# A change to a kernel

A Trainium2 kernel in raw Bass. Each change is traced through the code before it is run; then its result is given, and at the end why.

## The inputs

From the reference program:

~~~python
D_MODEL = 1024
BATCH = 1
SEQ = 1024
DEPTH = 1
CHUNK = 64
EPS = 1e-6
GDN_HEADS = 8
GDN_DK = 64
GDN_DV = 64
CONV_K = 4
GDN_QK = GDN_HEADS * GDN_DK
GDN_V = GDN_HEADS * GDN_DV
GDN_CONV_W = 2 * GDN_QK + GDN_V
FOX_HEADS = 8
FOX_DH = 64
FOX_W = FOX_HEADS * FOX_DH
Q_BLOCK = 128
N_BRANCH = 2
SPLIT_SIZES = (GDN_CONV_W, GDN_V, GDN_HEADS, GDN_HEADS,
               FOX_W, FOX_W, FOX_W, FOX_W, FOX_HEADS,
               N_BRANCH * D_MODEL)
D_IN = sum(SPLIT_SIZES)
kernel_name = "hybrid_gdn_fox_gated_merge"
_drawn_inputs = setup_inputs
def setup_inputs(seed: int = 0) -> dict:
    key = jax.random.key(seed)
    ks = jax.random.split(key, 20)
    f32 = jnp.float32
    nrm = lambda k, shape, scale: jax.random.normal(k, shape, f32) * scale
    gain = lambda k, shape: 1.0 + 0.02 * jax.random.normal(k, shape, f32)
    dt = jnp.exp(jax.random.uniform(ks[5], (DEPTH, GDN_HEADS), f32,
                                    math_log(0.001), math_log(0.1)))
    return {
        'x': jax.random.normal(ks[0], (BATCH, SEQ, D_MODEL), f32),
        'norm_w': gain(ks[1], (DEPTH, D_MODEL)),
        'w_in': nrm(ks[2], (DEPTH, D_MODEL, D_IN), D_MODEL ** -0.5),
        'gate_b': nrm(ks[3], (DEPTH, N_BRANCH * D_MODEL), 0.02),
        'conv_w': nrm(ks[4], (DEPTH, CONV_K, GDN_CONV_W), CONV_K ** -0.5),
        'a_log': jnp.log(jax.random.uniform(ks[6], (DEPTH, GDN_HEADS), f32, 1.0, 16.0)),
        'dt_bias': dt + jnp.log(-jnp.expm1(-dt)),
        'gdn_norm_w': gain(ks[7], (DEPTH, GDN_DV)),
        'f_bias': 2.0 + 0.1 * jax.random.normal(ks[8], (DEPTH, FOX_HEADS), f32),
        'fox_qn_w': gain(ks[9], (DEPTH, FOX_DH)),
        'fox_kn_w': gain(ks[10], (DEPTH, FOX_DH)),
        'fox_on_w': gain(ks[11], (DEPTH, FOX_DH)),
        'w_up_gdn': nrm(ks[12], (DEPTH, GDN_V, D_MODEL), GDN_V ** -0.5),
        'w_up_fox': nrm(ks[13], (DEPTH, FOX_W, D_MODEL), FOX_W ** -0.5),
        'w_out': nrm(ks[14], (DEPTH, D_MODEL, D_MODEL), D_MODEL ** -0.5),
        'final_norm_w': gain(ks[15], (D_MODEL,)),
    }
def setup_inputs(seed=0):
    import zlib
    import numpy as np
    out = dict(_drawn_inputs(seed))
    spreads = {}
    factors = {'norm_w': 3.235,
     'gate_b': 8.0,
     'gdn_norm_w': 8.0,
     'f_bias': 3.153,
     'fox_qn_w': 8.0,
     'fox_kn_w': 8.0,
     'fox_on_w': 8.0,
     'final_norm_w': 2.86}
    for name, (base, spread) in spreads.items():
        noise = np.random.default_rng([zlib.crc32(name.encode()), seed]).standard_normal(out[name].shape)
        drawn = base * np.exp(spread * noise) if base else spread * noise
        out[name] = __import__('jax').numpy.asarray(drawn.astype(out[name].dtype))
    for name, factor in factors.items():
        out[name] = (out[name] * factor).astype(out[name].dtype)
    return out
~~~

## The kernel

This version passes the check below. Parts that the changes do not touch are left out, as marked.

~~~python
import math
from contextlib import ExitStack
import concourse.bass as bass
from concourse import mybir
F32 = mybir.dt.float32
F32R = mybir.dt.float32r
I32 = mybir.dt.int32
ALU = mybir.AluOpType
ACT = mybir.ActivationFunctionType
ds = bass.ds
P = 128
HALF = 512
# ... lines 13 to 16 left out
C = 64
LN_SCALE = -0.5 * math.log(64.0)
def program(nc, x, norm_w, w_in, gate_b, conv_w, a_log, dt_bias, gdn_norm_w, f_bias,
# ... lines 20 to 24 left out
    PAIRS = H // 2
# ... lines 26 to 28 left out
    COL_Z = QKV
    COL_B = COL_Z + HW
    COL_A = COL_B + H
    COL_FOX = COL_A + H
    COL_F = COL_FOX + 4 * HW
    COL_GATE = COL_F + H
    QKV_T = QKV // P
    N_GDN = QKV_T + PAIRS
    N_FOX = 4 * PAIRS
    assert S == 2 * HALF and NT == 8 and KT == 8 and PAIRS == 4 and QKV_T == 12
    w_view = w_in[0].rearrange("(k p) n -> p k n", p=P)
    up_view = [w_up_gdn[0].rearrange("(k p) n -> p k n", p=P), w_up_fox[0].rearrange("(k p) n -> p k n", p=P)]
    rows_dram = nc.dram_tensor("rows_scratch", [3, H, S], F32, kind="Internal").ap()
    y_dram = nc.dram_tensor("y_scratch", [PAIRS * P, S], F32, kind="Internal").ap()
    m_dram = nc.dram_tensor("m_scratch", [D, S], F32, kind="Internal").ap()
    fox_dram = nc.dram_tensor("fox_scratch", [(N_FOX + PAIRS) * P, S], F32, kind="Internal").ap()
    ln_dram = nc.dram_tensor("ln_scratch", [2, H, S], F32, kind="Internal").ap()
    er_dram = nc.dram_tensor("er_scratch", [H, S], F32, kind="Internal").ap()
    fr_dram = nc.dram_tensor("fr_scratch", [PAIRS, 2, 2, S], F32, kind="Internal").ap()
    kk_dram = nc.dram_tensor("kk_scratch", [P, C, C], F32, kind="Internal").ap()
    ee_dram = nc.dram_tensor("ee_scratch", [P, C, C], F32, kind="Internal").ap()
    tt_dram = nc.dram_tensor("tt_scratch", [P, C, C], F32, kind="Internal").ap()
    kk_tile = kk_dram.rearrange("(h t c) j i -> t (c j) h i", h=H, c=2)
    ee_heads = ee_dram.rearrange("(b a x) j i -> b a j x i", b=2, a=PAIRS)
    tt_chunk = tt_dram.rearrange("(b a x) j i -> b x j a i", b=2, a=PAIRS)
    ctx = ExitStack()
    with ctx:
        def sem(name):
            return ctx.enter_context(nc.semaphore(name))
        def sb(name, shape, dt=F32, where=ctx):
            return where.enter_context(nc.sbuf_tensor(name, shape, dt))
        pj = ctx.enter_context(nc.psum_tensor("pj", [P, 2, HALF], F32))
        pa = ctx.enter_context(nc.psum_tensor("pa", [P, 2, HALF], F32))
        pb = ctx.enter_context(nc.psum_tensor("pb", [P, 2, HALF], F32))
        pc = ctx.enter_context(nc.psum_tensor("pc", [P, 2, HALF], F32))
        h_hi = sb("h_hi", [P, KT, S], F32R)
        h_lo = sb("h_lo", [P, KT, S], F32R)
        w_raw = sb("w_raw", [P, 2, KT, P])
# ... lines 67 to 72 stand in the diff
        eps_t = vecs[:, 0:1]
        gdn_nw = vecs[:, 1:2]
        fox_nw = {"q": vecs[:, 2:3], "k": vecs[:, 3:4], "o": vecs[:, 4:5]}
        sgn, bias_raw, bias_s, alog_raw, coef = (vecs[:, 5 + n:6 + n] for n in range(5))
        sel = sb("sel", [P, 32])
        tmp = sb("tmp", [P, S])
        consts_loaded = sem("consts_loaded")
        w_loaded = [sem("w_loaded0"), sem("w_loaded1")]
        w_hi_done = sem("w_hi_done")
        w_ready = sem("w_ready")
        pj_done = sem("pj_done")
        pj_free = sem("pj_free")
        SMALL_DMAS = 3
        def load_w(sp, m, col, slot):
            if not (isinstance(m, int) and m < 2):
                sp.wait_ge(w_ready, m - 1)
            sp.dma_start(w_raw[:, slot], w_view[:, :, ds(col, P)]).then_inc(w_loaded[slot], 16)
        def loads_of(m2, slot):
            return 16 * (m2 + 1) + (16 * (SMALL_DMAS - 1) if slot == 0 else 0)
        def split_hi(act, m, m2, slot):
            act.wait_ge(w_loaded[slot], loads_of(m2, slot))
            if not (isinstance(m, int) and m < 2):
                act.wait_ge(pj_done, 2 * (m - 1))
            nc.scalar.activation(w_hi[:, slot], w_raw[:, slot], ACT.Copy).then_inc(w_hi_done, 1)
        def split_lo(dve, m, slot):
            dve.wait_ge(w_hi_done, m + 1)
            nc.vector.tensor_tensor(w_lo[:, slot], w_raw[:, slot], w_hi[:, slot].bitcast(F32),
                                    ALU.subtract).then_inc(w_ready, 1)
        def project(pe, n, slot, half, k, banks=2):
            if k == 0:
                if half == 0:
                    pe.wait_ge(w_ready, n + 1)
                pe.wait_ge(pj_free, 2 * n + half + 3 - banks)
            o = pj[:, half * (banks - 1)]
            cols = slice(HALF * half, HALF * half + HALF)
            nc.tensor.matmul(o, w_hi[:, slot, k], h_hi[:, k, cols], start=(k == 0), stop=False)
            nc.tensor.matmul(o, w_hi[:, slot, k], h_lo[:, k, cols], start=False, stop=False)
            last = nc.tensor.matmul(o, w_lo[:, slot, k], h_hi[:, k, cols], start=False, stop=(k == KT - 1))
            if k == KT - 1:
                last.then_inc(pj_done, 1)
        outer = ctx.enter_context(ExitStack())
        with ExitStack() as same_place:
            qkv_r = sb("qkv_r", [P, QKV_T, S], F32R, where=same_place)
        qkv = sb("qkv", [P, QKV_T, S], where=outer)
        zg = sb("zg", [P, PAIRS, S], where=outer)
        st = outer.enter_context(ExitStack())
        big = sb("big", [P, C * C], where=st)
        att = sb("att", [P, C * C], where=st)
        xc = sb("xc", [P, CONV - 1 + S], where=st)
        ebuf = sb("ebuf", [P, S], where=st)
        rows_in = sb("rows_in", [P, P], where=st)
        stat = sb("stat", [P, NT], where=st)
        mq = sb("mq", [P, 4, C], where=st)
        rr = sb("rr", [P, 3, C], where=st)
        tokq = sb("tokq", [P, 3, C], where=st)
        tok3 = sb("tok3", [P, 4, 2 * NT, PAIRS], where=st)
# ... lines 129 to 135 stand in the diff
        xt, xs, nw_bc = qkv[:, 0:NT], qkv[:, NT:NT + 4], ebuf[:, :]
        u_row, e_row, sp_row, keep_row = (big[:, S * n:S * n + S] for n in range(4))
        crow = att[:, 0:S]
        k_sq = zg[:, :, :]
        q_sq = att[:, :].rearrange("p (a s) -> p a s", a=PAIRS)
        kk_st = att[:, :].rearrange("p (a s) -> p a s", a=PAIRS)[:, 2:4]
        lnrow = tmp[:, :]
        fst = xc[:, CONV - 1:].rearrange("p (a s) -> p a s", a=2)
        tm = zg[:, :, :].rearrange("p a (j i) -> p (a j) i", i=C)
        dk = big[:, :].rearrange("p (j i) -> p j i", i=C)
        de = att[:, :].rearrange("p (j i) -> p j i", i=C)
        ktail = big[:, :].rearrange("p (x a d) -> p x a d", x=2 * NT, a=PAIRS)
        at = att[:, :].rearrange("p (x a i) -> p x a i", x=2 * NT, a=PAIRS)
        tinv = tmp[:, :].rearrange("p (n c a i) -> p n c a i", n=2, c=2, a=PAIRS)
        from_keys = mq[:, :, :]
        zeroed = sem("zeroed")
        masks = sem("masks")
        x_loaded = [sem(f"x_loaded{t}") for t in range(NT)]
        nw_loaded = sem("nw_loaded")
        rstd_step = sem("rstd_step")
        xs_done = sem("xs_done")
        x_turned = sem("x_turned")
        h_hi_done = sem("h_hi_done")
        h_done = sem("h_done")
        vec_step = sem("vec_step")
        row_act = sem("row_act")
        row_dve = sem("row_dve")
        rows_stored = sem("rows_stored")
        conv_step = sem("conv_step")
        exp_done = sem("exp_done")
        silu_step = sem("silu_step")
        sq_done = sem("sq_done")
        ssq_mm = sem("ssq_mm")
        ln_done = sem("ln_done")
        ln_stored = sem("ln_stored")
        mq_loaded = sem("mq_loaded")
        r_done = sem("r_done")
        tokq_done = sem("tokq_done")
        tok_mm = sem("tok_mm")
# ... lines 175 to 230 left out
        SUBS = C - 2
# ... lines 232 to 242 left out
        def tok_cols(t):
            return slice(P * t, P * t + P)
        def half_rows(n):
            return slice(DH * n, DH * n + DH)
        def chunk_cols(x):
            return slice(C * x, C * x + C)
# ... lines 249 to 252 left out
        def o_banks(t):
            return pc if t % 2 == 0 else pa
# ... lines 255 to 258 left out
        with nc.Block() as block:
            @block.sync
            def _(sp):
# ... lines 262 to 290 left out
                def store_kk(g):
                    sp.wait_ge(kk_out, g + 1)
                    for t2 in range(2):
                        src = kk_st[:, g % 2, HALF * t2:HALF * t2 + HALF].rearrange("p (h i) -> p h i", i=C)
# ... lines 295 to 305 left out
                for n, src in enumerate((rows_dram[0], rows_dram[1], ln_dram[0])):
                    sp.dma_start(mq[:, n], src.rearrange("h (n i) -> (h n) i", i=C)).then_inc(mq_loaded, 16)
# ... lines 308 to 320 left out
                sp.dma_start(mq[:, 3], ln_dram[1].rearrange("h (n i) -> (h n) i", i=C)).then_inc(mq_loaded, 16)
# ... lines 322 to 324 left out
                sp.dma_start(er_dram.rearrange("h (n i) -> (h n) i", i=C), tokq[:, 0]).then_inc(er_stored, 16)
# ... lines 326 to 334 left out
                def load_er(t):
# ... lines 336 to 339 left out
                    for b in range(2):
                        sp.dma_start(er_slot(t)[half_rows(b)],
                                     er_dram[PAIRS * b:PAIRS * b + PAIRS, tok_cols(t)].partition_broadcast(DH)
# ... lines 343 to 383 left out
            def _(pool):
# ... lines 385 to 394 left out
                link(nc.gpsimd.memset(blk_ones[:, :], 0.0))
                link(nc.gpsimd.memset(blk_ones[0:DH, 0:DH], 1.0))
                link(nc.gpsimd.memset(blk_ones[DH:P, DH:P], 1.0))
# ... lines 398 to 400 left out
                def keep_lower(buf, made, keep):
                    for part in range(2):
                        rows = buf[:, 32 * part:32 * part + 32]
                        pool.wait_ge(made, part + 1)
                        nc.gpsimd.affine_select(rows, rows, pattern=[[-1, 32], [1, C]], base=-32 * part, channel_multiplier=0,
# ... lines 406 to 408 left out
                for t in range(NT):
                    pool.wait_ge(o_out, 3 * t + 3)
                    nc.gpsimd.tensor_tensor(vt_r[:, :, tok_cols(t)], vt[:, :, tok_cols(t)], kt_r[:, :, tok_cols(t)].bitcast(F32),
                                            ALU.subtract).then_inc(pool_part, 1)
            @block.scalar
            def _(act):
# ... lines 415 to 428 left out
                def high(t):
                    for b in range(2):
                        act.wait_ge(x_turned, 2 * t + b + 1)
                        nc.scalar.activation(h_hi[:, 4 * b:4 * b + 4, P * t:P * t + P],
                                             turn_banks[t % 2][:, b].rearrange("p (k c) -> p k c", c=P), ACT.Copy).then_inc(h_hi_done, 1)
# ... lines 434 to 440 left out
                nc.scalar.activation(w_hi[:, 0, :, 0:ROWS], w_raw[:, 0, :, 0:ROWS], ACT.Copy).then_inc(w_hi_done, 1)
# ... lines 442 to 452 left out
                def take_rows(half):
                    act.wait_ge(pj_done, 2 * half + 1)
                    nc.scalar.activation(u_row[0:ROWS, HALF * half:HALF * half + HALF], (pj, pc)[half][0:ROWS, 0], ACT.Identity,
                                         bias=bias_s[0:ROWS], scale=sgn[0:ROWS]).then_inc(pj_free, 1)
                def take_half(half, psum, count):
                    act.wait_ge(pj_done, count)
                    nc.scalar.activation(xc[:, CONV - 1 + HALF * half:CONV - 1 + HALF * half + HALF],
                                         psum, ACT.Copy).then_inc(pj_free, 1)
# ... lines 461 to 465 left out
                take_half(1, pc[:, 1], 4)
# ... lines 467 to 479 left out
                def take_spill(n, half):
# ... lines 481 to 487 left out
                    nc.scalar.activation(stage, pj[:, half], ACT.Copy).then_inc(pj_free, 1)
# ... lines 489 to 491 left out
                def silu_act(n):
                    act.wait_ge(conv_step, CONV * n)
                    act.wait_ge(silu_step, 2 * (n - 1))
                    nc.scalar.activation(ebuf[:, :], qkv[:, TILE_M[n]], ACT.Exp, scale=-1.0).then_inc(exp_done, 1)
                    if n < N_CONV:
                        take_half(0, pj[:, 0], 2 * n + 3)
                    else:
                        take_spill(N_Z, 0)
                    act.wait_ge(silu_step, 2 * (n - 1) + 1)
                    nc.scalar.activation(ebuf[:, :], ebuf[:, :], ACT.Ln).then_inc(exp_done, 1)
                    act.wait_ge(exp_done, 3 * (n - 1) + 2)
                    nc.scalar.activation(ebuf[:, :], ebuf[:, :], ACT.Exp, scale=-1.0).then_inc(exp_done, 1)
                def squares(n):
                    act.wait_ge(silu_step, 2 * n)
                    src, dst = (kt, k_sq) if n <= PAIRS else (qt, q_sq)
                    if n == PAIRS + 1:
                        act.wait_ge(rows_stored, 48)
                    if n == PAIRS + 3:
                        act.wait_ge(kk_stored[0], 64)
                        act.wait_ge(kk_stored[1], 64)
                    p = (n - 1) % PAIRS
                    nc.scalar.activation(dst[:, p], src[:, p], ACT.Square).then_inc(sq_done, 1)
                def log_sums(n):
                    act.wait_ge(ssq_mm, n + 1)
                    if n:
                        act.wait_ge(ln_stored, 32)
                    nc.scalar.activation(lnrow, pa[:, :, :].rearrange("p a s -> p (a s)"), ACT.Ln, bias=eps_t).then_inc(ln_done, 1)
                def take_kk(g):
                    act.wait_ge(kk_mm, g + 1)
                    if g < 2:
                        act.wait_ge(rows_stored, 48)
                    else:
                        act.wait_ge(kk_stored[g % 2], 32)
                    src = pb if g % 2 == 0 else pc
                    nc.scalar.activation(kk_st[:, g % 2].rearrange("p (t b x) -> p b t x", t=2, b=2),
                                         src[:, :, :].rearrange("p b (t x) -> p b t x", t=2), ACT.Copy).then_inc(kk_out, 1)
                def exp_wide(buf, before, done):
                    for part in range(2):
                        act.wait_ge(pool_part, before + part + 1)
# ... lines 531 to 537 stand in the diff
                        squares(n - 1)
                    if n == 2 * PAIRS + 1:
                        squares(n - 2)
                        squares(n - 1)
                    if n == 6:
                        log_sums(0)
                        take_kk(0)
                        take_kk(1)
                    if n == 7:
                        take_kk(2)
                        take_kk(3)
                    if n == 8:
                        act.wait_ge(r_done, 3)
                        nc.scalar.activation(tokq[:, 0], rr[:, 0], ACT.Exp).then_inc(tokq_done, 1)
                        nc.scalar.activation(tokq[:, 1], rr[:, 1], ACT.Exp, bias=mq[:, 0, C - 1:C], scale=-1.0).then_inc(tokq_done, 1)
                        nc.scalar.activation(tokq[:, 2], mq[:, 1], ACT.Exp).then_inc(tokq_done, 1)
                        nc.scalar.activation(glv[:, :], mq[:, 0, C - 1:C], ACT.Exp).then_inc(tokq_done, 1)
                    if n == 10:
                        log_sums(1)
                    if n == 12:
                        exp_wide(big, 0, dk_exp)
                    if n == 12:
                        act.wait_ge(r_done, 5)
                        act.wait_ge(tok_mm, 1)
                        nc.scalar.activation(tokq[:, 0], rr[:, 2], ACT.Exp).then_inc(er_exp, 1)
                    silu_act(n)
                def tile_operands(t):
                    act.wait_ge(k_turned, t + 1)
                    for x in (2 * t, 2 * t + 1):
                        for p in range(PAIRS):
                            last = nc.scalar.activation(ktail[:, x, p], pa[:, p // 2, chunk_cols(2 * (x % 2) + p % 2)], ACT.Copy,
                                                        scale=tok3[:, 1, x, p:p + 1])
                    last.then_inc(kv_scaled, 1)
                    act.wait_ge(v_turned1, t + 1)
                    for x in (2 * t, 2 * t + 1):
                        for p in range(PAIRS):
                            for b in range(2):
                                last = nc.scalar.activation(vt[half_rows(b), p, chunk_cols(x)],
                                                            pc[half_rows(0), b, chunk_cols(PAIRS * (x % 2) + p)],
                                                            ACT.Copy, scale=tok3[half_rows(0), 2 + b, x, p:p + 1])
# ... lines 578 to 599 left out
                def o_norms(t):
                    o_t, sq_t, rs_t = (buf[:, :, tok_cols(t)] for buf in (qt, vt, kt))
                    act.wait_ge(ossq_mm, t + 1)
                    nc.scalar.activation(rs_t, o_banks(t)[:, 0].rearrange("p (a c) -> p a c", c=P), ACT.Ln, bias=eps_t,
# ... lines 604 to 611 left out
                for t in range(NT):
# ... lines 613 to 623 left out
                    nc.scalar.activation(by_bank(qt[:, :, tok_cols(t)]), o_banks(t)[:, :, 0:2 * P].rearrange("p g (a c) -> p g a c", c=P),
                                         ACT.Copy).then_inc(o_out, 1)
                    act.wait_ge(o_out, 3 * t + 1)
                    nc.scalar.activation(vt[:, :, tok_cols(t)], qt[:, :, tok_cols(t)], ACT.Square).then_inc(o_out, 1)
                    act.wait_ge(o_out, 3 * t + 2)
                    nc.scalar.activation(kt_r[:, :, tok_cols(t)], vt[:, :, tok_cols(t)], ACT.Copy).then_inc(o_out, 1)
# ... lines 630 to 635 left out
            def _(dve):
# ... lines 637 to 723 left out
                def substitute(count):
                    for _ in range(count):
# ... lines 726 to 728 left out
                        w = C - 1 - j
                        part = tmp[:, 0:j * w].rearrange("p (c i) -> p c i", i=w)
                        dve.wait_ge(m_step, 2 * j - 1)
                        nc.vector.tensor_tensor(part, tm[:, j:j + 1, j + 1:C].broadcast_to([P, j, w]),
                                                tm[:, 0:j, j:j + 1].broadcast_to([P, j, w]), ALU.mult).then_inc(m_step, 1)
                        dve.wait_ge(m_step, 2 * j)
                        nc.vector.tensor_tensor(tm[:, 0:j, j + 1:C], tm[:, 0:j, j + 1:C], part, ALU.add).then_inc(m_step, 1)
                        done[0] += 1
                def spread(buf, part, left, right, done):
                    js = slice(32 * part, 32 * part + 32)
                    nc.vector.tensor_tensor(buf[:, js], left.unsqueeze(1).broadcast_to([P, 32, C]),
                                            right[:, js].unsqueeze(2).broadcast_to([P, 32, C]), ALU.subtract).then_inc(done, 1)
                for n in range(1, N_CONV + 1):
# ... lines 742 to 753 left out
                    if n == 12:
                        dve.wait_ge(tok_mm, 1)
                        nc.vector.tensor_copy(tok3[:, :, :, :].rearrange("p n x a -> p (n x a)"),
                                              pc[:, 0, 0:4 * C])
                        nc.vector.tensor_copy(gl[:, :, :].rearrange("p n a -> p (n a)"), pc[:, 1, 0:C])
# ... lines 759 to 766 left out
                def tile_scores(t):
# ... lines 768 to 770 left out
                    nc.vector.tensor_tensor(scores, pb[:, :, 0:PAIRS * C].rearrange("p g (x i) -> p g x i", x=2), scores,
                                            ALU.mult).then_inc(at_done, 1)
                def scale_q(t):
                    dve.wait_ge(er_loaded[t % 2], 32 * (t // 2) + 32)
                    dve.wait_ge(kq_mm, t + 1)
                    nc.vector.tensor_tensor(qt[:, :, tok_cols(t)], qt[:, :, tok_cols(t)], er_slot(t),
# ... lines 777 to 784 left out
                for n in range(N_Z, N_G):
# ... lines 786 to 793 left out
                    if n == KQ_AT + NT - 1:
                        assert done[0] == SUBS
                        dve.wait_ge(m_step, 2 * SUBS + 1)
                        nc.vector.memset(tm.rearrange("p j i -> p (j i)")[:, 0:C * C:C + 1], 1.0).then_inc(m_step, 1)
# ... lines 798 to 830 left out
                def o_scale(t):
                    o_t = qt[:, :, tok_cols(t)]
                    dve.wait_ge(ors_done, 2 * t + 2)
                    nc.vector.tensor_tensor(o_t, o_t, kt[:, :, tok_cols(t)], ALU.mult).then_inc(o_normed, 1)
# ... lines 835 to 862 left out
            def _(pe):
# ... lines 864 to 873 left out
                def project_half(n, half):
# ... lines 875 to 878 left out
                    o = (pj, pc)[half][used, n]
# ... lines 880 to 914 left out
                    if n:
                        pe.wait_ge(ln_done, 1)
                    for half in range(2):
                        for p in range(PAIRS):
                            last = nc.tensor.matmul(pa[32 * p:32 * p + 32, half], sel[:, :],
                                                    src[:, p, HALF * half:HALF * half + HALF], start=True, stop=True)
                    last.then_inc(ssq_mm, 1)
                def key_products(o, t, col):
                    for p in range(PAIRS):
                        for b in range(2):
                            for c in range(2):
                                cols = chunk_cols(2 * t + c)
                                last = nc.tensor.matmul(o[half_rows(c), b, col + C * p:col + C * p + C],
                                                        kt[half_rows(b), p, cols], kt[half_rows(b), p, cols],
                                                        start=True, stop=True)
                    return last
                def kk(g):
                    if g >= 2:
                        pe.wait_ge(kk_out, g - 1)
                    o = pb if g % 2 == 0 else pc
                    key_products(o, 2 * g, 0)
                    key_products(o, 2 * g + 1, PAIRS * C).then_inc(kk_mm, 1)
                for n in range(2, N_CONV + 1):
                    project_tile(n)
                    if n == 6:
                        head_sums(0, k_sq)
                        kk(0)
                        kk(1)
                    if n == 7:
                        kk(2)
                        kk(3)
                    if n == 11:
                        pe.wait_ge(tokq_done, 5)
                        pe.wait_ge(kk_out, 4)
                        perm = ident[:, :].rearrange("p (b a n) -> p b n a", b=2, a=PAIRS)
                        for b in range(2):
                            nc.tensor.matmul(pc[half_rows(b), 0, 0:C], tokq[:, 0], perm[:, b], start=True, stop=True)
                            nc.tensor.matmul(pc[half_rows(0), 0, chunk_cols(2 + b)], tokq[:, 2], perm[:, b],
                                             start=True, stop=True)
# ... lines 954 to 960 stand in the diff
                        head_sums(1, q_sq)
                for n in range(N_Z, N_G):
                    project_tile(n)
                    if KQ_AT <= n < KQ_AT + NT:
                        t = n - KQ_AT
                        pe.wait_ge(at_done, t)
                        pe.wait_ge(kv_scaled, 2 * t)
                        if t == 0:
                            pe.wait_ge(ln_done, 2)
                        for x in (2 * t, 2 * t + 1):
                            for p in (0, 2, 1, 3):
                                for b in range(2):
                                    last = nc.tensor.matmul(pb[half_rows(side(b, p)), p // 2, chunk_cols(2 * (x % 2) + p % 2)],
                                                            kt[half_rows(b), p, chunk_cols(x)], qt[half_rows(b), p, chunk_cols(x)],
                                                            start=True, stop=True)
                        last.then_inc(kq_mm, 1)
                        for x in (2 * t, 2 * t + 1):
                            for p in (0, 2, 1, 3):
                                for b in range(2):
                                    last = nc.tensor.matmul(pa[half_rows(side(b, p)), p // 2, chunk_cols(2 * (x % 2) + p % 2)],
                                                            kt[half_rows(b), p, chunk_cols(x)], ident[half_rows(b), half_rows(b)],
                                                            start=True, stop=True)
                        last.then_inc(k_turned, 1)
                        for x in (2 * t, 2 * t + 1):
                            for p in range(PAIRS):
                                for b in range(2):
                                    last = nc.tensor.transpose(pc[half_rows(0), b, chunk_cols(PAIRS * (x % 2) + p)],
                                                               vt[half_rows(b), p, chunk_cols(x)], ident[half_rows(b), half_rows(b)])
                        last.then_inc(v_turned1, 1)
                done = [0]
                def fill(count):
                    for _ in range(count):
                        tile, rest = divmod(done[0], 2 * KT)
                        project(pe, N_G + tile, (N_G + tile) % 2, rest // KT, rest % KT)
                        done[0] += 1
                def from_state(t, c):
                    x = 2 * t + c
                    now = state[:, x % 2]
                    cols = chunk_cols(x)
# ... lines 1000 to 1002 left out
                    if c == 0:
                        if t >= 2:
                            pe.wait_ge(ors_done, 2 * t - 3)
                        pe.wait_ge(qg_done, t + 1)
                    else:
                        pe.wait_ge(au_mm, x)
                    for p in range(PAIRS):
                        for b in range(2):
                            keys = nc.tensor.matmul(pb[half_rows(b), 0, chunk_cols(p)], kt[half_rows(b), p, cols],
                                                    now[half_rows(b), p], start=True, stop=True)
                            queries = nc.tensor.matmul(o_banks(t)[half_rows(1 - b), p // 2, chunk_cols(2 * (p % 2) + c)],
                                                       now[half_rows(b), p], qt[half_rows(b), p, cols],
                                                       start=(c == 0 and p % 2 == 0), stop=False, skip_group_check=True)
                    keys.then_inc(ks_mm, 1)
                    queries.then_inc(qs_mm, 1)
                def through(t, c):
                    x = 2 * t + c
                    pe.wait_ge(tt_loaded[t % 2], 64 * (t // 2) + 64)
                    pe.wait_ge(r_step, 2 * x + 2)
                    for p in (0, 2, 1, 3):
                        for b in range(2):
                            last = nc.tensor.matmul(pb[half_rows(side(b, p)), p // 2, U_COL + DH * (p % 2):U_COL + DH * (p % 2) + DH],
                                                    tinv[half_rows(b), t % 2, c, p],
                                                    vt[half_rows(b), p, chunk_cols(x)], start=True, stop=True)
                    last.then_inc(u_mm, 1)
                def from_values(t, c):
                    x = 2 * t + c
                    cols = chunk_cols(x)
                    pe.wait_ge(u_done, x + 1)
                    pe.wait_ge(qs_mm, x + 1)
                    for p in range(PAIRS):
                        for b in range(2):
                            rows = half_rows(side(b, p))
                            states = nc.tensor.matmul(pb[half_rows(b), p // 2, S_COL + DH * (p % 2):S_COL + DH * (p % 2) + DH],
                                                      ktail[rows, x, p], vt[rows, p, cols],
                                                      start=True, stop=True)
                            outs = nc.tensor.matmul(o_banks(t)[half_rows(1 - b), p // 2, chunk_cols(2 * (p % 2) + c)], vt[rows, p, cols],
                                                    at[rows, x, p], start=False, stop=True, skip_group_check=True)
                    states.then_inc(su_mm, 1)
# ... lines 1042 to 1049 stand in the diff
                    from_state(t, 0)
                    fill(2)
                    through(t, 0)
                    fill(1)
                    if t:
                        o_sums(t - 1)
                    from_values(t, 0)
                    fill(2)
                    from_state(t, 1)
                    fill(2)
                    through(t, 1)
                    fill(2)
                    from_values(t, 1)
                    fill(2)
                o_sums(NT - 1)
                fill(KT)
                assert done[0] == 2 * (N3 - N_G) * KT + KT
        st.close()
        outer.close()
        fa = sb("fa", [P, KT, S])
        rv = sb("rv", [P, 2, S])
        with ExitStack() as late:
            ohl = sb("ohl", [P, KT, 2, D], F32R, where=late)
            fn_bc = sb("fn_bc", [P, D], where=late)
            fstat = sb("fstat", [P, 2, 3], where=late)
        st = ctx.enter_context(ExitStack())
        mst = sb("mst", [P, HALF], where=st)
        gate = sb("gate", [P, HALF], where=st)
        identr = sb("identr", [P, DH], F32R, where=st)
        maskr = sb("maskr", [P, P], F32R, where=st)
        mask_swap = sb("mask_swap", [P, P], F32R, where=st)
        mcol = sb("mcol", [P, P], where=st)
        ccol = sb("ccol", [P, H * NT], where=st)
        usq = sb("usq", [P, HALF], where=st)
        fk = sb("fk", [P, S], where=st)[:, :]
        fac = sb("fac", [P, HALF], where=st)
        lift = sb("lift", [P, HALF], F32R, where=st)
        up_hi = sb("up_hi", [P, 2, PAIRS, P], F32R, where=st)
        up_lo = sb("up_lo", [P, 2, PAIRS, P], F32R, where=st)
        ya_hi = sb("ya_hi", [P, PAIRS, S], F32R, where=st)
        ya_lo = sb("ya_lo", [P, PAIRS, S], F32R, where=st)
        up_raw = sb("up_raw", [P, PAIRS, P], where=st)
        mpart = sb("mpart", [P, 2], where=st)
        onesr = sb("onesr", [P, 1], F32R, where=st)
        ngb = sb("ngb", [P, 2 * KT], where=st)
        with ExitStack() as own:
            qk = sb("qk", [P, 4, S], F32R, where=own)
        ma = sb("ma", [P, 2, S], where=st)
        gates = sb("gates", [P, 4, HALF], where=st)
# ... lines 1099 to 1114 left out
        score_banks = ((pa[:, 0], pb[:, 0]), (pa[:, 1], pc[:, 0]))
        pv_bank = pc[:, 1]
        side_bank = pb[:, 1]
        xo = w_raw[:, :, :, :].rearrange("p a k n -> p a (k n)")
        m_hi, m_lo = h_hi, h_lo
        banks = (pj, pa, pb, pc)
        up_banks = (pa[:, 0], pa[:, 1], pb[:, 0], pb[:, 1], pc[:, 0], pc[:, 1])
# ... lines 1122 to 1162 left out
        ss_mm = sem("ss_mm")
# ... lines 1164 to 1248 left out
        with nc.Block() as block:
# ... lines 1250 to 1380 left out
            def _(act):
# ... lines 1382 to 1390 left out
                def row_norms(p):
                    act.wait_ge(fsum_mm, p + 1)
                    act.wait_ge(f_normed, 2 * p)
                    nc.scalar.activation(rbc[:, 0:HALF], side_bank, ACT.Ln, bias=eps_t, scale=1.0 / DH).then_inc(frow_act, 1)
                    act.wait_ge(frow_act, 2 * p + 1)
                    nc.scalar.activation(rbc[:, 0:HALF], rbc[:, 0:HALF], ACT.Exp, scale=-0.5).then_inc(frow_act, 1)
                def high_part(p, n):
# ... lines 1398 to 1402 left out
                    nc.scalar.activation(dst, src, ACT.Copy).then_inc(qk_hi, 1)
                def split_w_hi(tile):
# ... lines 1405 to 1407 left out
                    nc.scalar.activation(w_hi[:, slot], w_raw[:, 0], ACT.Copy).then_inc(w_hi_done, 1)
                def split_up_hi(tile):
# ... lines 1410 to 1415 left out
                    nc.scalar.activation(up_hi[:, tile % 2], up_source(tile), ACT.Copy).then_inc(up_hi_done, 1)
# ... lines 1417 to 1447 left out
                def take_out(p, h):
# ... lines 1449 to 1454 left out
                    nc.scalar.activation(u_buf[:, half_cols(h)], pv_bank, ACT.Copy).then_inc(usq_done, 1)
                    if n:
                        act.wait_ge(ss_mm, n)
                    nc.scalar.activation(usq[:, :], pv_bank, ACT.Square).then_inc(usq_done, 1)
                def sum_square(n):
# ... lines 1460 to 1462 left out
                    nc.scalar.activation(fac[:, :], side_bank, ACT.Square, scale=math.sqrt(EPS)).then_inc(den_sq, 1)
                def out_norm(n):
                    act.wait_ge(ss_mm, n + 1)
                    nc.scalar.activation(fac[:, :], side_bank, ACT.Ln, scale=1.0 / DH).then_inc(t_act, 1)
                    act.wait_ge(t_act, 2 * n + 1)
                    nc.scalar.activation(fac[:, :], fac[:, :], ACT.Exp, scale=-0.5).then_inc(t_act, 1)
                def values_out(p, h):
# ... lines 1470 to 1472 left out
                    nc.scalar.activation(v_tok[:, 4 * h:4 * h + 4], side_bank.rearrange("p (t d) -> p t d", d=P),
                                         ACT.Copy).then_inc(v_out, 1)
                def ya_high(k):
                    nc.scalar.activation(ya_hi[:, k], zg[:, k], ACT.Copy).then_inc(ya_hi_done, 1)
# ... lines 1477 to 1490 left out
                for hh in range(2):
                    nc.scalar.activation(identr[head_rows(hh), :], ident[head_rows(hh), head_rows(hh)], ACT.Copy)
                    nc.scalar.activation(mask_swap[head_rows(hh), :], mst[head_rows(1 - hh), 0:P], ACT.Copy)
                nc.scalar.activation(maskr[:, :], mst[:, 0:P], ACT.Copy).then_inc(const_made, 2)
                nc.scalar.activation(onesr[:, :], ones[:, :], ACT.Copy).then_inc(const_made, 1)
                act.wait_ge(c_turned, 1)
                nc.scalar.activation(ccol[:, 0:H * NT], side_bank[:, 0:H * NT], ACT.Copy, scale=-1.0).then_inc(const_made, 1)
# ... lines 1498 to 1557 left out
                def out_high(k):
                    act.wait_ge(wo_loaded[k % 2], 16 * (k // 2 + 1))
                    nc.scalar.activation(ohl[:, k, 0], wo_raw[:, k % 2], ACT.Copy).then_inc(o_hi_done, 1)
# ... lines 1561 to 1564 left out
                for i in range(KT + 1):
# ... lines 1566 to 1568 left out
                    if i == 0:
                        act.wait_ge(up_done, 2 * KT)
                        for k in range(PAIRS):
# ... lines 1572 to 1575 left out
                            nc.scalar.activation(yb_hi[:, k], yb_raw[k], ACT.Copy).then_inc(yb_hi_done, 1)
# ... lines 1577 to 1583 left out
                    if i in (2, 3):
                        if i == 2:
                            act.wait_ge(yb_ready, PAIRS)
                            act.wait_ge(m_stored, 16 * 2 * KT)
                            act.wait_ge(ss_mm, 2 * PAIRS)
# ... lines 1589 to 1592 left out
                for k in range(KT):
                    act.wait_ge(up2_read, 2 * k + 2)
                    nc.scalar.activation(m_hi[:, k], merged[:, k], ACT.Copy).then_inc(m_hi_done, 1)
# ... lines 1596 to 1627 left out
            def _(dve):
# ... lines 1629 to 1694 left out
                def spread_max(p, h):
# ... lines 1696 to 1702 left out
                    nc.vector.tensor_tensor(lift[:, :].rearrange("p (b c) -> p b c", c=P),
                                            side_bank[:, 0:P].unsqueeze(1).broadcast_to([P, 4, P]),
# ... lines 1705 to 1716 left out
                def add_squares(n):
                    dve.wait_ge(den_sq, n + 1)
                    dve.wait_ge(usq_done, 2 * n + 2)
                    nc.vector.tensor_tensor(usq[:, :], usq[:, :], fac[:, :], ALU.add).then_inc(u_step, 1)
# ... lines 1721 to 1875 left out
            def _(pe):
# ... lines 1877 to 1925 left out
                def head_sums(p):
# ... lines 1927 to 1930 left out
                    for n in range(4):
                        last = nc.tensor.matmul(side_bank[32 * n:32 * n + 32], sel[:, :], src[n // 2][:, half_cols(n % 2)],
# ... lines 1933 to 1957 left out
                def turn_max(p, h):
# ... lines 1959 to 1969 left out
                    nc.tensor.matmul(side_bank[:, 0:P], mcol[:, :], ident[:, :], start=True, stop=True).then_inc(rt_mm, 1)
# ... lines 1971 to 1994 left out
                            last = nc.tensor.matmul(bank(sum_unit(v), hh)[:, off + DH * part:off + DH * part + DH],
                                                    turn[head_rows(hh), :], identr[head_rows(hh), :], start=False,
                                                    stop=(part == 1))
                            if part:
                                last.then_inc(score_mm[hh], 1)
                def values(p, v):
                    h, j = slot(v)
                    cols = span_of(v)
                    if v == 0:
                        pe.wait_ge(v_out, 2 * p + 2)
                        if p == 0:
                            pe.wait_ge(up_free, 2)
                    if j == 0 and 2 * p + h:
                        pe.wait_ge(usq_done, 2 * (2 * p + h))
                    for hh in range(2):
                        pe.wait_ge(p_exp[hh], SLOTS * p + v + 1)
                    for hh in range(2):
                        src = weight[v % 2][hh] if j else total[h][hh]
                        last = nc.tensor.matmul(pv_bank[head_rows(hh), cols], v_tok[:, j, head_rows(hh)], src[:, cols],
                                                start=(j == 0), stop=(j == 4 * h + 3), skip_group_check=True)
                    last.then_inc(pv_mm, 1)
                def weight_sums(p, h):
                    n = 2 * p + h
                    pe.wait_ge(acc_done, adds_through(p, (3, SLOTS - 1)[h]))
                    if h:
                        pe.wait_ge(t_act, 2 * n - 1)
                    elif p + 1 < PAIRS:
                        pe.wait_ge(frow_act, 2 * (p + 1) + 1)
                    else:
                        pe.wait_ge(r_made, n + 2)
                    for hh in range(2):
                        last = nc.tensor.matmul(side_bank[head_rows(hh)], ones[:, :].broadcast_to([P, DH]), total[h][hh],
                                                start=True, stop=True)
                    last.then_inc(den_mm, 1)
                def square_sums(p, h):
                    n = 2 * p + h
                    pe.wait_ge(u_step, 2 * n + 1 + h)
                    if h == 0:
                        pe.wait_ge(den_sq, 2 * p + 1)
                    elif p + 1 < PAIRS:
                        pe.wait_ge(v_out, 2 * (p + 1) + 2)
                    nc.tensor.matmul(side_bank, blk_ones[:, :], usq[:, :], start=True, stop=True).then_inc(ss_mm, 1)
                def turn_values(p, h):
                    if h == 0:
                        pe.wait_ge(v_loaded, 16 * p + 16)
                        if p:
                            pe.wait_ge(den_sq, 2 * p)
                        else:
                            pe.wait_ge(const_made, 6)
                    else:
                        pe.wait_ge(r_made, 2 * p + 1)
                    for t in range(4):
                        last = nc.tensor.transpose(side_bank[:, P * t:P * t + P], fv[:, P * (4 * h + t):P * (4 * h + t) + P],
                                                   ident[:, :])
                    last.then_inc(v_turned, 1)
                for k in range(KT):
                    gate_product(1, k)
                    if k == KT // 2 - 1:
                        head_sums(0)
                for k in range(KT):
                    gate_product(2, k)
                pe.wait_ge(c_rows, 16)
                pe.wait_ge(frow_act, 1)
                nc.tensor.transpose(side_bank[:, 0:H * NT], mst[0:H * NT, P:2 * P], ident[0:H * NT, 0:H * NT]).then_inc(c_turned, 1)
                pe.wait_ge(ya_ready, PAIRS)
                pe.wait_ge(pj_free, 2 * N3 + 4)
                for v, bank_of in enumerate((pj[:, 1], pv_bank)):
                    for k in range(PAIRS):
                        up_product(v, k, bank_of, ya_hi, ya_lo)
                done[0] = AHEAD
                for p in range(PAIRS):
                    if p:
                        values(p - 1, SLOTS - 2)
                        values(p - 1, SLOTS - 1)
                        weight_sums(p - 1, 1)
                    max_scores(p, 0)
                    max_scores(p, 1)
                    fill(3)
                    max_scores(p, 2)
                    turn_values(p, 0)
                    max_scores(p, 3)
                    fill(5)
                    turn_max(p, 0)
# ... lines 2078 to 2156 left out
        st.close()
# ... lines 2158 to 2175 left out
~~~

## The check

Each version is built for the chip and then run in the instruction-level simulator with its race detector on. The run must end, and the outputs must be finite and agree with the reference within bounds. A version can fail by a data race, a semaphore race, a deadlock, NaN or inf, wrong values, a read of memory that it has not written, or a refusal by the build. The simulator fills memory that was never written with NaN and refuses most reads of bytes that still belong to an earlier tile. The race detector takes semaphore waits and drains, with what follows from them, as order. Queue order serves between TensorE's matmuls and transposes, except in the row-tile case below; on another engine it does not order a compute instruction's write after an earlier compute instruction's read, whatever the distance. It also counts as data races, when nothing orders them, two engines on one PSUM bank and 32-partition quadrant, reads included; two matmuls from different row tiles of one tiling mode into one bank and quadrant; and two Pool instructions in which different Q7 cores both read or both write the same 16 partitions, the cores being counted from each operand's start partition. A wait on an engine's compute instruction covers its earlier compute instructions. Most reads of SBUF or PSUM bytes last written under another tensor's name are refused, padding included.

## Change 1, to the kernel above

~~~diff
--- before.py
+++ after.py
@@ -67,6 +67,8 @@
         w_hi = sb("w_hi", [P, 2, KT, P], F32R)
         w_lo = sb("w_lo", [P, 2, KT, P], F32R)
         ident = sb("ident", [P, P])
+        with ExitStack() as same_place:
+            blk_r = sb("blk_r", [P, P], F32R, where=same_place)
         blk_ones = sb("blk_ones", [P, P])
         cst = sb("cst", [P, P])
         vecs = sb("vecs", [P, 16])
@@ -129,7 +131,6 @@
         gl = sb("gl", [P, 2 * NT, PAIRS], where=st)
         glr = sb("glr", [P, 1, C], where=st)
         glv = sb("glv", [P, 1], where=st)
-        blk_o = sb("blk_o", [P, P], F32R, where=st)
         state = sb("state", [P, 3, PAIRS, DH], where=st)
         qt, kt, vt = (qkv[:, PAIRS * n:PAIRS * (n + 1)] for n in range(3))
         kt_r, vt_r = (qkv_r[:, PAIRS * n:PAIRS * (n + 1)] for n in (1, 2))
@@ -531,7 +532,7 @@
                         rows = buf[:, HALF * 4 * part:HALF * 4 * part + HALF * 4]
                         nc.scalar.activation(rows, rows, ACT.Exp).then_inc(done, 1)
                 act.wait_ge(masks, 8)
-                nc.scalar.activation(blk_o[:, :], blk_ones[:, :], ACT.Copy)
+                nc.scalar.activation(blk_r[:, :], blk_ones[:, :], ACT.Copy)
                 for n in range(1, N_CONV + 1):
                     take_qkv(n)
                     if 2 <= n <= PAIRS + 3:
@@ -954,7 +955,7 @@
                             for p in range(0, PAIRS, 2):
                                 nc.tensor.matmul(pc[half_rows(side(b, p)), 0, C:2 * C].rearrange("p (n a) -> p n a", a=PAIRS)[:, :, p:p + 2],
                                                  tokq[:, 1], perm[:, b, :, p:p + 2], start=True, stop=True)
-                        last = nc.tensor.matmul(pc[:, 1, 0:C].rearrange("p (n a) -> p a n", a=PAIRS), blk_ones[:, :],
+                        last = nc.tensor.matmul(pc[:, 1, 0:C].rearrange("p (n a) -> p a n", a=PAIRS), blk_r[:, :].bitcast(F32),
                                                 glr[:, 0].rearrange("p (a n) -> p a n", a=PAIRS), start=True, stop=True)
                         last.then_inc(tok_mm, 1)
                     if n == 10:
@@ -1042,8 +1043,8 @@
                     outs.then_inc(au_mm, 1)
                 def o_sums(t):
                     pe.wait_ge(pool_part, 4 + t + 1)
-                    nc.tensor.matmul(o_banks(t)[:, 0], blk_o[:, :], kt_r[:, :, tok_cols(t)], start=True, stop=False)
-                    nc.tensor.matmul(o_banks(t)[:, 0], blk_o[:, :], vt_r[:, :, tok_cols(t)], start=False,
+                    nc.tensor.matmul(o_banks(t)[:, 0], blk_r[:, :], kt_r[:, :, tok_cols(t)], start=True, stop=False)
+                    nc.tensor.matmul(o_banks(t)[:, 0], blk_r[:, :], vt_r[:, :, tok_cols(t)], start=False,
                                      stop=True).then_inc(ossq_mm, 1)
                 for t in range(NT):
                     fill(1)
~~~

### Trace

1. The hunks, in order.
- Hunk 1 allocates `blk_r`, `[P, P]` F32R, inside `same_place`, which closes before `blk_ones` is allocated.
- Hunk 2 removes the separate SBUF tensor `blk_o`.
- Hunk 3 changes the destination of the ScalarE Copy after `act.wait_ge(masks, 8)` from `blk_o` to `blk_r`; the source stays `blk_ones`.
- Hunk 4 changes the stationary operand of the last matmul at `n == 11` (output `pc[:, 1, 0:C]`, semaphore `tok_mm`) from `blk_ones` to `blk_r[:, :].bitcast(F32)`.
- Hunk 5 changes the stationary operand of both `o_sums` matmuls from `blk_o` to `blk_r`.

2. Where does `blk_r` lie? It has 128 elements of 4 bytes, 512 bytes per partition, and is released when the `with` ends. `blk_ones`, also 512 bytes per partition, is the next allocation and takes the released place. The name `same_place` states that intent, and the kernel uses the same construction for `qkv_r` and `qkv`. The two names cover the same bytes. SBUF use falls by the 512 bytes of `blk_o`, so space is no concern.

3. First writer: the Pool engine writes `blk_ones[:, :]` with 0.0, then `blk_ones[0:DH, 0:DH]` and `blk_ones[DH:P, DH:P]` with 1.0, each through `link`. All 128 by 128 elements are then last written under the name `blk_ones`. These lines are unchanged.

4. Hunk 3: the Copy reads `blk_ones` behind `act.wait_ge(masks, 8)`, the wait that already guarded this read. At that moment the bytes carry the name `blk_ones`, so the read is accepted. The same instruction writes all 128 partitions by 128 columns as `blk_r`, in place, element for element. The values 0.0 and 1.0 survive the rounding to F32R. Afterwards every one of the 512 bytes per partition is last written under `blk_r`. The write is SBUF, 4-byte aligned, from ScalarE, which is a legal destination.

5. Does the new in-place write race with a reader of those bytes? Before the change it went to private bytes; now any first-block reader of `blk_ones` is exposed. The only printed ones were this Copy and the matmul of hunk 4. Whether DVE or Pool read `blk_ones` in the left-out ranges is not printed.

6. Hunk 4: is the ScalarE write ordered before the TensorE read? The Copy carries no increment. The matmul stands behind `pe.wait_ge(tokq_done, 5)`; ScalarE increments `tokq_done` four times at `n == 8`, after the Copy in its stream. A count of 4 against a wait for 5 means one further increment sits in a left-out line. Reaching 5 needs the printed ScalarE increments unless more than one is hidden, and `pe.wait_ge(kk_out, 4)` settles it independently: `take_kk(0)` to `take_kk(3)` on ScalarE give 1 to 4, all after the Copy. A wait on an engine's compute instruction covers its earlier compute instructions, so the read is ordered. The name read is `blk_r`, the last writer's. The bitcast gives F32 against the F32 moving operand `glr`, the same dtypes as before.

7. Hunk 5: `o_sums(t)` waits for `pool_part` at 5 for t = 0, 8 for t = 3, 12 for t = 7. It follows the `kk_out` wait of step 6 on the TensorE queue, so the Copy is complete. The operand is F32R written by ScalarE as F32R, paired with F32R `kt_r` and `vt_r`. The name matches and the block-ones values are intact.

8. Which reads still use the old name? The second block has, in `square_sums`, `nc.tensor.matmul(side_bank, blk_ones[:, :], usq[:, :], start=True, stop=True).then_inc(ss_mm, 1)`. The diff does not touch it. Both tensors keep their address: `blk_ones` is allocated in `ctx`, not in `st` or `outer`, so it outlives the two `close()` calls. Is `blk_ones` rewritten under its own name between the Copy and this matmul? The printed writers are only the three memsets of step 3, which precede the Copy through `masks`. The second block's constant copies write `identr`, `mask_swap`, `maskr`, `onesr` and `ccol`, and the diff adds no write. So the first call, `square_sums(0, 0)` with n = 0, after `u_step` reaches 1 and `den_sq` reaches 1, reads bytes last written as `blk_r` under the name `blk_ones`. The check refuses such a read, although the numbers in those bytes are right.

9. Remaining places: no semaphore count changes, no wait is removed with `blk_o`, and no PSUM bank or output slice moves, so no deadlock or bank conflict arises from the diff. An F32R-written tensor read through `.bitcast(F32)` by a matmul is a plain 4-byte reinterpretation; the Trainium skill does not say that it is refused.

10. Weighing: the first-block accesses to `blk_r` are ordered by `masks` and `kk_out` and carry the right name. The read of `blk_ones` in `square_sums` happens on every schedule after the rename by the Copy, so it is certain, and it ranks above a build refusal or a race in unprinted lines, neither of which the printed lines show. The run should stop there on a read of another tensor's bytes.

Verdict before the run: it reads memory that it has not written, or goes out of bounds (chance of passing: 7 in 100).

### Result

The version read memory that it had not written, or went out of bounds.

~~~text
RuntimeError: Attempt to read data for sbuf tensor blk_ones (id: 13) accessed memory that's potentially conflicting with
  - blk_r (line 59, 
~~~

## Trying a fix

Step 8 found this fault: blk_ones (id: 13) is the name square_sums reads, and blk_r is the name the ScalarE Copy wrote over those bytes. The message is cut after blk_r's "line 59,". The remaining printed reader must use blk_r, as the matmul at n == 11 does.

~~~diff
--- before.py
+++ after.py
@@ -2035,5 +2035,5 @@
                     elif p + 1 < PAIRS:
                         pe.wait_ge(v_out, 2 * (p + 1) + 2)
-                    nc.tensor.matmul(side_bank, blk_ones[:, :], usq[:, :], start=True, stop=True).then_inc(ss_mm, 1)
+                    nc.tensor.matmul(side_bank, blk_r[:, :].bitcast(F32), usq[:, :], start=True, stop=True).then_inc(ss_mm, 1)
                 def turn_values(p, h):
                     if h == 0:
~~~

The matmul now reads the bytes under their last writer's name, as F32 beside the F32 operand usq, with the exact values 0.0 and 1.0. The Copy is ordered before it by the kk_out wait earlier on the TensorE queue. No count or allocation changes. The remaining risk is a reader of blk_ones in a left-out line, likely absent, since the printed parts show its writers and the other users. Chance of passing: 88 in 100.

The patched version passed the check.

The run confirms that the read in `square_sums` was the one refused, since the patch changes only that operand; the patched version was not run on a chip. It only quiets the check: the matmul reads the same bytes in the same order as before. It gives up no overlap and no part of the change. That no left-out line reads `blk_ones` in conflict was a guess marked "likely" in the forecast, and the pass bears it out for this check.

## Why change 1 failed

The deciding rule is the check's own: most reads of bytes last written under another tensor's name are refused, and the read of `blk_ones` by this matmul is one of them. In the kernel before the change this line was safe because the Copy wrote the separate tensor `blk_o`, which left the Pool memsets as the last writers of `blk_ones`. The code shows an objection of the checker only, since the Copy refills the bytes with the same values.

The trace in hindsight. Step 8 decided it and holds, by finding the untouched `blk_ones` read in `square_sums`. Step 2 inferred the shared address from the `same_place` construction, and the message confirms it. Step 6 rested on a left-out fifth `tokq_done` increment but closed the order through `kk_out` reaching 4. Step 8 also rested on no rewrite of `blk_ones` in left-out lines; the failure, gone once this one operand was renamed, bears that out. The patched version settles, for the build and the simulator, the doubts of steps 5 and 9: no unprinted `blk_ones` reader conflicts with the in-place Copy, and the `.bitcast(F32)` matmul operand is accepted.

To carry over. When a change puts a second tensor name over the same SBUF bytes and writes through it, search the whole kernel, later blocks included, for every read under the old name that comes after that write and before those bytes are written again under the old name.
